# A change to a kernel

A Trainium2 kernel in raw Bass. Each change is traced through the code before it is run; then its result is given, and at the end why.

## The inputs

From the reference program:

~~~python
D_MODEL = 1024
BATCH = 1
SEQ = 512
DEPTH = 2
DA_HEADS = 4
DA_QK = 64
DA_V = 2 * DA_QK
DA_WIDTH = DA_HEADS * DA_V
ROPE_DIM = DA_QK // 4
ROPE_THETA = 500000.0
Q_BLOCK = 128
SC_WIDTH = 256
SC_CONV = 3
S5_WIDTH = 256
S5_GROUP = 16
S5_GROUPS = S5_WIDTH // S5_GROUP
S5_STATE = 64
M2_HEADS = 4
M2_HEAD_DIM = 64
M2_WIDTH = M2_HEADS * M2_HEAD_DIM
M2_GROUPS = 2
M2_STATE = 128
M2_CONV = 4
M2_CHUNK = 128
M2_XBC = M2_WIDTH + 2 * M2_GROUPS * M2_STATE
D_MIX = DA_WIDTH + SC_WIDTH + S5_WIDTH + M2_WIDTH
OFF_Q = 0
OFF_K = OFF_Q + DA_WIDTH
OFF_V = OFF_K + DA_WIDTH
OFF_SC = OFF_V + DA_WIDTH
OFF_S5 = OFF_SC + 3 * SC_WIDTH
OFF_M2Z = OFF_S5 + S5_WIDTH
OFF_M2XBC = OFF_M2Z + M2_WIDTH
OFF_M2DT = OFF_M2XBC + M2_XBC
D_PROJ = OFF_M2DT + M2_HEADS
D_FF = 2816
FFN_CONV = 3
EPS = 1e-6
kernel_name = "hybrid_parallel_heads_diffattn_shortconv_s5_ssd"
~~~

The reference program's inputs, by name, type and shape:

~~~text
x: float32 [1, 512, 1024]
ln1_g: float32 [2, 1024]
w_in: float32 [2, 1024, 3588]
qk_norm_g: float32 [2, 2, 64]
da_lambda: float32 [2, 4, 64]
subln_g: float32 [2, 128]
sc_conv_w: float32 [2, 3, 256]
s5_lam_re: float32 [2, 16, 64]
s5_lam_im: float32 [2, 16, 64]
s5_log_dt: float32 [2, 16]
s5_b_re: float32 [2, 16, 64, 16]
s5_b_im: float32 [2, 16, 64, 16]
s5_c_re: float32 [2, 16, 16, 64]
s5_c_im: float32 [2, 16, 16, 64]
s5_d: float32 [2, 256]
s5_w_glu: float32 [2, 256, 256]
s5_b_glu: float32 [2, 256]
m2_conv_w: float32 [2, 4, 768]
m2_conv_b: float32 [2, 768]
m2_dt_bias: float32 [2, 4]
m2_a_log: float32 [2, 4]
m2_d: float32 [2, 4]
m2_norm_g: float32 [2, 256]
w_out: float32 [2, 1280, 1024]
ln2_g: float32 [2, 1024]
ffn_w_gate: float32 [2, 1024, 2816]
ffn_w_up: float32 [2, 1024, 2816]
ffn_conv_w: float32 [2, 3, 2816]
ffn_w_down: float32 [2, 2816, 1024]
~~~

## The kernel

This version passes the check below. Parts that the changes do not touch are left out, as marked.

~~~python
from contextlib import ExitStack
import numpy as np
import concourse.bass as bass
from concourse import mybir
F32 = mybir.dt.float32
F32R = mybir.dt.float32r
BF16 = mybir.dt.bfloat16
ALU = mybir.AluOpType
ACT = mybir.ActivationFunctionType
AX = mybir.AxisListType.X
L = 2
D, T, P = 1024, 512, 128
KD = D // P
NQ = T // P
HEADS, QK = 4, 64
ROPE = 16
THETA = 500000.0
SJ, SH = 8, 32
M2H, M2P = 4, 64
FF, FHALF = 22, 11
MIXA, MIXB, MIXC, MIXD = 0, 4, 6, 8
MIXED = 10
KEARLY = MIXED - HEADS
STEPS = HEADS * NQ
TABLE_AT = [2, 5, 14, 16, 18, 20, 22, 24]
BESIDE = [3, 5, 7, 9, 11, STEPS - 1]
HEAD_BANK = [1, 1, 0, 6]
EPS = 1e-6
NIN = 28
FINE, COARSE = 32, 16
NT = FINE + COARSE
NEG = -1e30
INV2PI = float(np.float32(1 / (2 * np.pi)))
ROUND = float(1.5 * 2**23)
# ... lines 35 to 37 left out
PI_CAP = 3.1415925
# ... lines 39 to 42 left out
NCONST = _o
# ... lines 44 to 49 left out
NPAR = _o
# ... lines 51 to 55 left out
NPRE = _o
def build(nc, A):
    with ExitStack() as ctx:
        arena_end = [0]
        def sb(name, shape, dt=F32, at=None):
            size = int(np.prod(shape[1:])) * (2 if dt == BF16 else 4)
            size = -(-size // 32) * 32
            off = arena_end[0] if at is None else at
            if at is None:
                arena_end[0] += size
            offsets[name] = off
            return nc.alloc_sbuf_tensor_at(name, list(shape), dt, offset=base + off)
        def sem(name):
            return ctx.enter_context(nc.semaphore(name))
# ... lines 70 to 81 left out
        v = sb("v", [P, NQ, HEADS * P])
        xbc = sb("xbc", [P, 6, T], at=offsets["qk"])
        z = sb("z", [P, 2, T], at=offsets["qk"] + 6 * T * 4)
        xbt = sb("xbt", [P, NQ, 4, P], at=offsets["v"])
        u = sb("u", [P, 2, T])
        pad = sb("pad", [P, 2, 4 + T])
        G = sb("G", [P, 6, T])
# ... lines 89 to 96 left out
        def early(name, shape, dt=F32):
            t = sb(name, shape, dt, at=pre_end[0])
            pre_end[0] += -(-int(np.prod(shape[1:])) * 4 // 32) * 32
            return t
        pre = early("pre", [P, L, NPRE])
        ph0, kk0, lo0 = [early(n, [P, L * SJ, NT]) for n in ("phase", "turns", "phase_low")]
# ... lines 103 to 111 left out
        wglu = sb("wglu", [P, 2, 256])
        xds = sb("xds", [P, NQ - 1, M2H, M2P])
        s5im = sb("s5im", [P, T], at=offsets["xds"])
        hst = sb("hst", [P, NQ - 1, M2H, M2P])
        rot = sb("rot", [P, L, 2, SJ, NT])
        rho_all = sb("rho_all", [P, L, SJ])
# ... lines 118 to 121 left out
        cbf = sb("cbf", [P, 2, P], BF16)
        wdth = sb("wdth", [P, KD, M2H], F32R)
        wdtl = sb("wdtl", [P, KD, M2H], F32R)
        s16 = sb("s16", [P, 12, NQ * M2H])
        mlam_all = sb("mlam_all", [P, L])
        soft = sb("soft", [P, 2, 8])
        assert arena_end[0] <= arena_bytes, (arena_end[0], arena_bytes)
        bank = [ctx.enter_context(nc.psum_tensor(f"bank{b}", [P, T], F32)) for b in range(8)]
# ... lines 130 to 132 left out
        eps = cst[:, CONSTS["eps"]]
        adt = s16[:, 3, :]
        dve_bank = [sem(f"dve_bank{b}") for b in range(8)]
        act_bank = [sem(f"act_bank{b}") for b in range(8)]
        dve_free = [sem(f"dve_free{b}") for b in range(8)]
        act_free = [sem(f"act_free{b}") for b in range(8)]
        unit_done, unit_out, resid = sem("unit_done"), sem("unit_out"), sem("resid")
# ... lines 140 to 145 left out
        dve_own, pool_own = sem("dve_own"), sem("pool_own")
        par_ready, setup_exp, setup_exp_done, phase_ready, phase_sin = [
            sem(n) for n in ("par_ready", "setup_exp", "setup_exp_done", "phase_ready", "phase_sin")]
        xh_full, sq_full, sq_free, xk_ready, rms_ready = [
            sem(n) for n in ("xh_full", "sq_full", "sq_free", "xk_ready", "rms_ready")]
        wdt_ready, dt_ready, dt_abs, dt_exp, adt_ready = [
            sem(n) for n in ("wdt_ready", "dt_ready", "dt_abs", "dt_exp", "adt_ready")]
        conv_out, xbc_silu, decay_go, decay_exp, z_silu = [
            sem(n) for n in ("conv_out", "xbc_silu", "decay_go", "decay_exp", "z_silu")]
        xbt_ready, logs_ready, m2_exp, mix_ready, mix_read = [
            sem(n) for n in ("xbt_ready", "logs_ready", "m2_exp", "mix_ready", "mix_read")]
# ... lines 157 to 169 left out
        def counter():
            at = {}
            def nth(s, k=1):
                at[s.num] = at.get(s.num, 0) + k
                return at[s.num]
            return nth
        def chain(own):
            at = [0]
            def step(i):
                i.then_inc(own, 1)
                at[0] += 1
            def now():
                return at[0]
            return step, now
        def unit_out_of(l, s):
            return l * (NIN + 4 * FHALF) + s + 1
        def par_of(l, name, i=0, n=1):
            return par_all[:, l, PARAMS[name][0] + i:PARAMS[name][0] + i + n]
        G_FIRST, G_IN, G_OE, G_OL, G_GU, G_DN = (A["w_first"], KD * P), (A["w_in"], KD * P), \
            (A["w_oe"], KEARLY * P), (A["w_ol"], HEADS * P), \
            (A["w_gu"], KD * P), (A["w_dn"], FHALF * P)
        UNITS = []
# ... lines 192 to 197 left out
        COLS = [group[1] for group, _, _ in UNITS]
        def unit_bank(s):
            return s % 4 if 2 <= s <= 9 else s % 2
        blk = ctx.enter_context(nc.Block())
        @blk.sync
# ... lines 203 to 223 left out
        def _(pool):
            nth = counter()
            own, owned = chain(pool_own)
            tt = nc.gpsimd.tensor_tensor
            unit = iter(range(len(UNITS)))
            temp_free = []
            def low():
                g = next(unit)
                p, cols = g % 2, COLS[g]
                pool.wait_ge(wh_full, g + 1)
                if g >= 2:
                    pool.wait_ge(unit_done, g - 1)
                tt(wl[:, p, 0:cols], raw[:, p, 0:cols], wh[:, p, 0:cols].bitcast(F32),
                   ALU.subtract).then_inc(wl_full, 1)
            def table(l, j):
# ... lines 239 to 242 left out
                shape = [P, COARSE, FINE]
                cc, sc = [rot[:, l, i, j, FINE:NT].unsqueeze(2).broadcast_to(shape) for i in range(2)]
                cfn, sfn = [rot[:, l, i, j, 0:FINE].unsqueeze(1).broadcast_to(shape) for i in range(2)]
                cos, sin = [t[:, :] for t in tab[j % 2]]
                cos3, sin3, t3 = [t.rearrange("p (a b) -> p a b", a=COARSE) for t in (cos, sin, s5t[:, :])]
                tt(cos3, cc, cfn, ALU.mult)
                if temp_free:
                    pool.wait_ge(*temp_free.pop())
                own(tt(t3, sc, sfn, ALU.mult))
                pool.wait_ge(pool_own, owned())
                own(tt(cos, cos, s5t[:, :], ALU.subtract))
                tt(sin3, sc, cfn, ALU.mult)
                pool.wait_ge(pool_own, owned())
                own(tt(t3, cc, sfn, ALU.mult))
                pool.wait_ge(pool_own, owned())
                tt(sin, sin, s5t[:, :], ALU.add).then_inc(tab_full, 1)
                temp_free.append((tab_full, l * SJ + j + 1))
            def s5_imaginary(l, j):
                cs, sn = [t[:, :] for t in tab[j % 2]]
                pool.wait_ge(s5w_ready, nth(s5w_ready, 2))
                if j:
                    pool.wait_ge(s5_summed, l * SJ + j)
                tt(s5im[:, :], sB[:, :], sn, ALU.mult)
                pool.wait_ge(*temp_free.pop())
                tt(s5t[:, :], sD[:, :], cs, ALU.mult).then_inc(s5w_read, 1)
                pool.wait_ge(s5w_read, l * SJ + j + 1)
                tt(s5im[:, :], s5im[:, :], s5t[:, :], ALU.add).then_inc(s5im_ready, 1)
                temp_free.append((s5im_ready, l * SJ + j + 1))
            def output_matrix(l):
                cs = [P, SJ, SH]
                c_re, c_im = [cmat[:, l, i].rearrange("p (b c) -> p b c", b=SJ) for i in range(2)]
                f_re, f_im = [factors[:, i, l].unsqueeze(2).broadcast_to(cs) for i in range(2)]
                t = [G[:, 2 + i // 2, (i % 2) * SJ * SH:(i % 2 + 1) * SJ * SH].rearrange("p (a b) -> p a b", a=SJ)
                     for i in range(4)]
                tt(t[0], c_re, f_re, ALU.mult)
                own(tt(t[1], c_im, f_im, ALU.mult))
                tt(t[2], c_re, f_im, ALU.mult)
                own(tt(t[3], c_im, f_re, ALU.mult))
                pool.wait_ge(pool_own, owned())
                tt(cf[:, 0], t[0], t[1], ALU.add)
# ... lines 283 to 297 left out
        def _(pe):
# ... lines 299 to 302 left out
            number = iter(range(len(UNITS)))
            def claim(b, freed, k=1):
                if b in free_at:
                    pe.wait_ge(*free_at[b])
                if freed is xbc_silu:
                    raised(unit_out)
                free_at[b] = (freed, raised(freed, k))
            def unit(b, K, hi, lo, out, ready=None, within=None):
                g = next(number)
# ... lines 312 to 332 left out
            def units(n, K, hi, lo, out, ready=None):
                for i in range(n):
                    unit(i % 2, K, hi, lo, out, ready if i == 0 else None)
            def rms_sum():
                pe.wait_ge(sq_free, nth(sq_free, KD))
                claim(7, act_free[7])
                mm(bank[7][:, :], ones, ssum[:, :], start=True, stop=True).then_inc(act_bank[7], 1)
            def dt_rows():
                pe.wait_ge(wdt_ready, nth(wdt_ready))
                claim(5, dve_free[5])
                for n, (a, b) in enumerate(((wdth, xl), (wdth, xh), (wdtl, xh))):
                    for k in range(KD):
                        w = mm(bank[5][0:M2H, :], a[:, k, :], b[:, k, :], start=(n == k == 0),
                               stop=(n == 2 and k == KD - 1))
                w.then_inc(dve_bank[5], 1)
            def dt_turn():
                pe.wait_ge(dve_free[5], raised(dve_free[5], 0))
                claim(5, dve_free[5])
                for t in range(NQ):
                    w = nc.tensor.transpose(bank[5][:, t * M2H:(t + 1) * M2H], G[0:M2H, 5, t * P:(t + 1) * P],
                                            ident[0:M2H, 0:M2H])
                w.then_inc(dve_bank[5], 1)
            def s5_in(l, j):
                if j == 0:
                    pe.wait_ge(unit_out, unit_out_of(l, 1))
                    pe.wait_ge(mats_full, 32 * (l + 1))
                    pe.wait_ge(cf_ready, nth(cf_ready))
                r = SH * (j % 4)
                for c in range(2):
                    claim(2 + c, (s5x_ready, dve_free[3])[c])
                    mm(bank[2 + c][:, :], bmat[r:r + SH, c, j // 4, :],
                       u[r:r + SH, j // 4, :], start=True, stop=True).then_inc(dve_bank[2 + c], 1)
            def s5_out(j):
                r = SH * (j % 4)
                if j % 4 == 0:
                    claim(6, y_ready)
                pe.wait_ge(s5x_ready, nth(s5x_ready))
                mm(bank[6][r:r + SH, :], cf[:, 0, j, :], sE[:, :], start=True, stop=False).then_inc(s5x_read, 1)
                pe.wait_ge(s5im_ready, nth(s5im_ready))
                mm(bank[6][r:r + SH, :], cf[:, 1, j, :], s5im[:, :], start=False, stop=True).then_inc(s5_summed, 1)
            def s5_glu():
                pe.wait_ge(gelu_done, nth(gelu_done, 2))
                for i in range(2):
                    claim(i, glu_full)
                    for k in range(2):
                        w = mm(bank[i][:, :], wglu[:, k, i * P:(i + 1) * P], u[:, k, :], start=(k == 0), stop=(k == 1))
                    w.then_inc(act_bank[i], 1)
            def m2_sums():
                pe.wait_ge(adt_ready, nth(adt_ready))
                claim(7, dve_free[7])
                mm(bank[7][:, 0:16], tri, adt, start=True, stop=True)
                mm(bank[7][:, 16:32], ones, adt, start=True, stop=True).then_inc(dve_bank[7], 1)
            def m2_turn(t):
                b = (4, 7)[t % 2]
                claim(b, dve_free[b])
                for i in range(4 if t < NQ - 1 else 2):
                    w = nc.tensor.transpose(bank[b][:, i * P:(i + 1) * P], xbc[:, i, t * P:(t + 1) * P], ident)
                w.then_inc(dve_bank[b], 1)
            def m2_states(t):
                pe.wait_ge(xbt_ready, nth(xbt_ready))
                if t % 2 == 0:
                    claim(5, dve_free[5])
                for g in range(2):
                    c = (2 * (t % 2) + g) * P
                    w = mm(bank[5][:, c:c + P], xbt[:, t, 2 + g, :],
                           xds[:, t, 2 * g:2 * g + 2, :].rearrange("p h c -> p (h c)"), start=True, stop=True)
                if t:
                    w.then_inc(dve_bank[5], 1)
            def m2_scores(g):
                claim(7, dve_free[7])
                for t in range(NQ):
                    c = slice(t * P, (t + 1) * P)
                    w = mm(bank[7][:, c], xbc[:, 2 + g, c], xbc[:, 4 + g, c], start=True, stop=True)
                w.then_inc(dve_bank[7], 1)
            def m2_decays(h):
                claim(4, m2_exp)
                for t in range(NQ):
                    c = slice(t * P, (t + 1) * P)
                    w = mm(bank[4][:, c], adt[:, t * M2H + h:t * M2H + h + 1].broadcast_to([P, P]), tri,
                           start=True, stop=True)
                w.then_inc(dve_bank[4], 1)
# ... lines 414 to 428 left out
            def m2_norm():
                claim(7, act_free[7])
                for i in range(2):
                    pe.wait_ge(m2sq_ready, nth(m2sq_ready))
                    w = mm(bank[7][:, :], ones, xbc[:, 2 + i, :], start=(i == 0), stop=(i == 1))
                w.then_inc(act_bank[7], 1)
            def qk_mean(t):
                pe.wait_ge(sqk_ready, nth(sqk_ready))
                claim(4, act_free[4])
                mm(bank[4][:, :], block1, G[:, 2, :], start=True, stop=True).then_inc(act_bank[4], 1)
                claim(5, qk_done)
                mm(bank[5][:, :], permg[:, t % 2, :], G[:, t % 2, :], start=True, stop=True).then_inc(dve_bank[5], 1)
            def v_turn(l, h):
                pe.wait_ge(unit_out, unit_out_of(l, NIN - HEADS + h))
                claim(4, v_ready)
                for t in range(NQ):
                    w = nc.tensor.transpose(bank[4][:, t * P:(t + 1) * P], G[:, h % 2, t * P:(t + 1) * P], ident)
                w.then_inc(act_bank[4], 1)
# ... lines 447 to 461 left out
            def turn(n):
                pe.wait_ge(probs_ready, nth(probs_ready))
                claim(4, probs_turned)
                for k in range(n % NQ + 1):
                    w = nc.tensor.transpose(bank[4][:, k * P:(k + 1) * P], G[:, 2 * (n % 2), k * P:(k + 1) * P], ident)
                w.then_inc(act_bank[4], 1)
            def attend(n):
                h, q = n // NQ, n % NQ
                if q == 0:
                    claim(5, head_copied)
                pe.wait_ge(probs_turned, nth(probs_turned))
                for k in range(q + 1):
                    w = mm(bank[5][:, q * P:(q + 1) * P], v[:, k, h * P:(h + 1) * P],
                           G[:, 4 + n % 2, k * P:(k + 1) * P], start=(k == 0), stop=(k == q))
                if q == NQ - 1:
                    w.then_inc(dve_bank[5], 1)
            def head_sum(b):
                pe.wait_ge(osq_ready, nth(osq_ready))
                claim(b, head_ln)
                mm(bank[b][:, :], ones, pad[:, 0, 4:4 + T], start=True, stop=True).then_inc(act_bank[b], 1)
            pe.wait_ge(par_ready, 1)
            early_hi, early_lo = mh[:, MIXB:MIXED, :], ml[:, MIXB:MIXED, :]
            for l in range(L):
# ... lines 485 to 488 left out
                def beside(s):
                    if s == 6:
                        m2_sums()
                    if s == 11:
                        m2_apply(0)
                for s in range(2, NIN):
                    unit(unit_bank(s), KD, xh, xl, xbc_silu if 2 <= s <= 7 else unit_out,
                         within=lambda: beside(s - 1))
                    if s == 2:
                        dt_turn()
                    if s == 7:
                        pe.wait_ge(xbc_silu, 6 * l + 4)
                        m2_turn(0)
                        m2_turn(1)
# ... lines 503 to 505 left out
                    if s == 9:
                        m2_decays(0)
                        pe.wait_ge(xbc_silu, 6 * l + 6)
                        m2_states(0)
                        m2_states(1)
# ... lines 511 to 575 left out
        def _(act):
# ... lines 577 to 580 left out
            def prep(n=1):
                for _ in range(n):
                    g = next(unit)
                    p, cols = g % 2, COLS[g]
                    act.wait_ge(raw_full[p], 16 * (g // 2 + 1))
                    if g >= 2:
                        act.wait_ge(wh_free, g - 1)
                    fn(wh[:, p, 0:cols], raw[:, p, 0:cols], ACT.Copy).then_inc(wh_full, 1)
            def norm_tile(l, k, gain, arrived=None):
                n, p = next(normed), k % 2
                if arrived is None:
                    act.wait_ge(resid, nth(resid))
                elif k % (KD // 2) == 0:
                    act.wait_ge(*arrived[2 * k // KD])
                fn(xh[:, k, :], x[:, k, :], ACT.Copy, scale=par_of(l, gain, k)).then_inc(xh_full, 1)
                if n >= 2:
                    act.wait_ge(sq_free, n - 1)
                fn(G[:, p, :], x[:, k, :], ACT.Square).then_inc(sq_full, 1)
            logged = counter()
            def rsqrt_mean(out, b, n, done):
                fn(out, bank[b][:, :], ACT.Ln, scale=1.0 / n, bias=eps).then_inc(act_free[b], 1)
                act.wait_ge(act_free[b], logged(act_free[b]))
                fn(out, out, ACT.Exp, scale=-0.5).then_inc(done, 1)
            def ln_exp_tables():
                nc.scalar.preload_act_table_set("natural_log_exp_and_others")
            def rms():
                ln_exp_tables()
                act.wait_ge(act_bank[7], nth(act_bank[7]))
                rsqrt_mean(rbc[:, :], 7, D, rms_ready)
            def emit(tile, buf):
                act.wait_ge(em_full, nth(em_full))
                fn(mh[:, tile, :], buf, ACT.Copy).then_inc(em_high, 1)
# ... lines 613 to 619 left out
            norm_tile(0, 0, "g1", x_in)
            prep()
            norm_tile(0, 1, "g1", x_in)
            prep()
            for k in range(2, KD):
                norm_tile(0, k, "g1", x_in)
            act.wait_ge(phase_ready, 1)
            for l in range(L):
                fn(rot[:, l, 1].rearrange("p a b -> p (a b)"),
                   ph0[:, l * SJ:(l + 1) * SJ, :].rearrange("p a b -> p (a b)"), ACT.Sin)
            fn(kk0[:].rearrange("p a b -> p (a b)"), ph0[:].rearrange("p a b -> p (a b)"), ACT.Sin,
               scale=0.5).then_inc(phase_sin, 1)
            for l in range(L):
                fn(s16[:, 8, 0:M2H], par_of(l, "alog", 0, M2H), ACT.Exp)
                prep()
                rms()
                def m2_head(h):
                    act.wait_ge(logs_ready, nth(logs_ready))
                    fn(m2buf[h % 2][0], m2buf[h % 2][0], ACT.Exp)
                    fn(m2buf[h % 2][1], bank[4][:, :], ACT.Exp).then_inc(m2_exp, 1)
                def m2_square(i):
                    act.wait_ge(yz_ready, nth(yz_ready))
                    fn(xbc[:, 2 + i, :], xbc[:, i, :], ACT.Square).then_inc(m2sq_ready, 1)
                def qk_square(t):
                    act.wait_ge(unit_out, unit_out_of(l, 16 + t))
                    fn(G[:, 2, :], G[:, t % 2, :], ACT.Square).then_inc(sqk_ready, 1)
                def s5_copy(j):
                    for k, (out, b) in enumerate(((sD, 2), (sB, 3))):
                        act.wait_ge(s5_scanned, nth(s5_scanned))
                        if j and k == 0:
                            act.wait_ge(s5w_read, l * SJ + j)
                        fn(out[:, :], bank[b][:, :], ACT.Copy).then_inc(s5w_ready, 1)
                def gelu(i):
                    act.wait_ge(y_ready, nth(y_ready))
                    fn(u[:, i, :], u[:, i, :], ACT.Gelu_apprx_tanh).then_inc(gelu_done, 1)
                    ln_exp_tables()
                def v_copy(h):
                    act.wait_ge(act_bank[4], nth(act_bank[4]))
                    fn(v[:, :, h * P:(h + 1) * P], bank[4][:, :].rearrange("p (t c) -> p t c", t=NQ),
                       ACT.Copy).then_inc(v_ready, 1)
                for s in range(1, NIN):
                    prep()
                    if s == 2:
                        act.wait_ge(dt_abs, nth(dt_abs))
                        fn(s16[:, 1, :], s16[:, 1, :], ACT.Exp, scale=-1.0).then_inc(dt_exp, 1)
                    if 2 <= s <= 7:
                        act.wait_ge(conv_out, nth(conv_out))
                        fn(xbc[:, s - 2, :], bank[unit_bank(s)][:, :], ACT.Silu).then_inc(xbc_silu, 1)
                    if s == 6:
                        act.wait_ge(decay_go, nth(decay_go))
                        fn(s16[:, 6, :], s16[:, 6, :], ACT.Exp)
                        fn(s16[:, 7, :], s16[:, 5, :], ACT.Exp).then_inc(decay_exp, 1)
                    if 8 <= s <= 9:
                        act.wait_ge(unit_out, unit_out_of(l, s))
                        fn(z[:, s - 8, :], z[:, s - 8, :], ACT.Silu).then_inc(z_silu, 1)
                    if s == 9:
                        ln_exp_tables()
                        m2_head(0)
                    if 11 <= s <= 13:
                        m2_head(s - 10)
                    if s == 12:
                        m2_square(0)
                    if s == 14:
                        emit(MIXB, G[:, 4, :])
                        m2_square(1)
                    if s == 15:
                        emit(MIXB + 1, G[:, 5, :])
                    if s == 16:
                        act.wait_ge(act_bank[7], nth(act_bank[7]))
                        rsqrt_mean(z[:, 0, :], 7, 2 * P, m2_rms)
                    if s == 17:
                        for i in range(2):
                            emit(MIXD + i, xbc[:, 4 + i, :])
                    if 17 <= s <= 24:
                        act.wait_ge(act_bank[4], nth(act_bank[4]))
                        rsqrt_mean(G[:, 3 + (s - 17) % 2, :], 4, QK, qk_rms)
                    if 16 <= s <= 23:
                        qk_square(s - 16)
                    if s == 10 or s >= 14 and s % 2 == 0:
                        s5_copy(0 if s == 10 else (s - 12) // 2)
                    if s >= 25:
                        v_copy(s - 25)
                    if s == 21:
                        gelu(0)
                def exps(n):
                    w, s = (n % NQ + 1) * P, n % 2
                    for c in range(2):
                        act.wait_ge(exp_go, nth(exp_go))
                        fn(G[:, 2 * s + c, 0:w], bank[(2, 3, 6, 7)[2 * s + c]][:, 0:w], ACT.Exp,
                           bias=soft[:, s, c:c + 1], accum_out=soft[:, s, 2 + c:3 + c]).then_inc(exp_done, 1)
                def head_square():
                    act.wait_ge(head_copied, nth(head_copied))
                    fn(pad[:, 0, 4:4 + T], ssum[:, :], ACT.Square).then_inc(osq_ready, 1)
                def head_log(b):
                    act.wait_ge(act_bank[b], nth(act_bank[b]))
                    fn(rbc[:, :], bank[b][:, :], ACT.Ln, scale=1.0 / P, bias=eps).then_inc(head_ln, 1)
                def head_rms(h):
                    act.wait_ge(head_ln, l * HEADS + h + 1)
                    fn(rbc[:, :], rbc[:, :], ACT.Exp, scale=-0.5).then_inc(onorm_done, 1)
# ... lines 719 to 721 left out
                for n in range(STEPS):
# ... lines 723 to 729 left out
                    if n == 0:
                        for i, gate in enumerate((sA, sB)):
                            act.wait_ge(act_bank[i], nth(act_bank[i]))
                            fn(gate[:, :], bank[i][:, :], ACT.Sigmoid, bias=par_of(l, "bglu", i)).then_inc(glu_full, 1)
                        ln_exp_tables()
                    if n == 1:
# ... lines 736 to 758 left out
                def ffn_tile(i, first):
                    if not first:
                        prep()
                    act.wait_ge(g_ready, nth(g_ready))
                    fn(G[:, 1, :], G[:, 0, :], ACT.Silu).then_inc(g_silu, 1)
                    prep()
                    act.wait_ge(h_ready, nth(h_ready))
                    fn(mh[:, i, :], G[:, 3, :], ACT.Copy).then_inc(h_high, 1)
# ... lines 767 to 779 left out
        def _(dve):
            nth = counter()
            own, owned = chain(dve_own)
            tt, ts, stt = nc.vector.tensor_tensor, nc.vector.tensor_scalar, nc.vector.scalar_tensor_tensor
            copy = nc.vector.tensor_copy
            MUL, ADD, SUB = ALU.mult, ALU.add, ALU.subtract
            outs, sums = counter(), counter()
            freed = counter()
            def flat(ap):
                return ap.rearrange("p a b -> p (a b)")
            def after(i):
                own(i)
                dve.wait_ge(dve_own, owned())
            def norm_tile(l, k, gain, summed):
                dve.wait_ge(xh_full, nth(xh_full))
                stt(xl[:, k, :], x[:, k, :], par_of(l, gain, k), xh[:, k, :].bitcast(F32), MUL, SUB).then_inc(xk_ready, 1)
                dve.wait_ge(sq_full, nth(sq_full))
                if k:
                    dve.wait_ge(sq_free, summed - 1)
                tt(ssum[:, :], ssum[:, :], G[:, k % 2, :], ADD).then_inc(sq_free, 1)
            def scaled(out, b):
                dve.wait_ge(unit_done, nth(unit_done))
                tt(out, bank[b][:, :], rbc[:, :], MUL).then_inc(unit_out, 1)
                return outs(unit_out)
            def taps(out, p, weights, bias=None):
                n = len(weights)
                if bias is None:
                    after(ts(out, pad[:, p, 4:4 + T], weights[n - 1], None, MUL))
                else:
                    after(ts(out, pad[:, p, 4:4 + T], weights[n - 1], bias, MUL, ADD))
                for k in range(1, n - 1):
                    after(stt(out, pad[:, p, 4 - k:4 - k + T], weights[n - 1 - k], out, MUL, ADD))
                return stt(out, pad[:, p, 5 - n:5 - n + T], weights[0], out, MUL, ADD)
            def taps_in_bank(b, p, weights, bias):
                n, out = len(weights), bank[b][:, :]
                after(ts(out, pad[:, p, 4:4 + T], weights[n - 1], bias, MUL, ADD))
                for k in range(1, n - 1):
                    after(stt(out, pad[:, p, 4 - k:4 - k + T], weights[n - 1 - k], out, MUL, ADD))
                stt(out, pad[:, p, 5 - n:5 - n + T], weights[0], out, MUL, ADD).then_inc(conv_out, 1)
            def emit_low(tile, buf):
                dve.wait_ge(em_high, nth(em_high))
                tt(ml[:, tile, :], buf, mh[:, tile, :].bitcast(F32), SUB).then_inc(mixed_ready, 1)
            def residual(o, p):
                dve.wait_ge(unit_done, nth(unit_done))
                tt(x[:, o, :], x[:, o, :], bank[p][:, :], ADD).then_inc(resid, 1)
            def finish_x(l, gain):
                after(nc.vector.memset(ssum[:, :], 0.0))
                residual(0, 0)
                for k in range(KD - 1):
                    residual(k + 1, 1 - k % 2)
                    norm_tile(l, k, gain, sums(sq_free))
                norm_tile(l, KD - 1, gain, sums(sq_free))
            def parameters(l):
                w = par_of(l, "wdt", 0, KD * M2H)
                copy(flat(wdth[:]), w)
                ts(par_of(l, "subg"), par_of(l, "subg"), par_of(l, "oneml"), None, MUL)
                after(ts(par_of(l, "qkg"), par_of(l, "qkg"), QK ** -0.5, None, MUL))
                tt(flat(wdtl[:]), w, flat(wdth[:]).bitcast(F32), SUB).then_inc(wdt_ready, 1)
                for i in range(2):
                    ts(permg[:, i, :], perm, par_of(l, "qkg", i), None, MUL)
            def dt_scaled():
                dve.wait_ge(dve_bank[5], nth(dve_bank[5]))
                tt(G[0:M2H, 5, :], bank[5][0:M2H, :], rbc[0:M2H, :], MUL).then_inc(dve_free[5], 1)
                freed(dve_free[5])
            def m2_dt(l):
                a, e = [s16[:, i, :] for i in (0, 1)]
                by_head = [P, NQ, M2H]
                dve.wait_ge(dve_bank[5], nth(dve_bank[5]))
                tt(a.rearrange("p (a b) -> p a b", a=NQ), bank[5][:, 0:16].rearrange("p (a b) -> p a b", a=NQ),
                   par_of(l, "dtb", 0, M2H).unsqueeze(1).broadcast_to(by_head), ADD).then_inc(dve_free[5], 1)
                dve.wait_ge(dve_free[5], freed(dve_free[5]))
                stt(e, a, -1.0, a, MUL, ALU.max).then_inc(dt_abs, 1)
                own(ts(a, a, 0.0, None, ALU.max))
            def m2_log():
                e, s, sq, rec = [s16[:, i, :] for i in (1, 2, 9, 11)]
                dve.wait_ge(dt_exp, nth(dt_exp))
                after(ts(rec, e, 2.0, None, ADD))
                after(nc.vector.reciprocal(rec, rec))
                after(tt(s, e, rec, MUL))
                own(tt(sq, s, s, MUL))
            def m2_series():
                sq, q = [s16[:, i, :] for i in (9, 10)]
                dve.wait_ge(dve_own, owned())
                after(ts(q, sq, 1.0 / 17, None, MUL))
                for c in (15, 13, 11, 9, 7, 5, 3):
                    after(stt(q, q, 1.0 / c, sq, ADD, MUL))
            def m2_steps():
                a, s, q = [s16[:, i, :] for i in (0, 2, 10)]
                by_head = [P, NQ, M2H]
                dve.wait_ge(dve_own, owned())
                after(stt(q, q, 1.0, s, ADD, MUL))
                after(stt(a, q, 2.0, a, MUL, ADD))
                stt(adt.rearrange("p (a b) -> p a b", a=NQ), a.rearrange("p (a b) -> p a b", a=NQ), -1.0,
                    s16[:, 8, 0:M2H].unsqueeze(1).broadcast_to(by_head), MUL, MUL).then_inc(adt_ready, 1)
            def reduced(ph, extra, k):
                if extra is not None:
                    after(tt(k, ph, extra, ADD))
                after(ts(k, ph if extra is None else k, INV2PI, ROUND, MUL, ADD))
                after(ts(k, k, ROUND, None, SUB))
                for c in (C1, C2, C3):
                    after(stt(ph, k, -c, ph, MUL, ADD))
                if extra is not None:
                    after(tt(ph, ph, extra, ADD))
            dt, r, F, _, th, thl, nre, nim, m2, inv, a, b, c, d, k = [s8[:, i] for i in range(15)]
            lre, lim = pre[:, :, PRE["lre"]], pre[:, :, PRE["lim"]]
            ph, kk, lo = [flat(t[:]) for t in (ph0, kk0, lo0)]
            def s5_angles():
                copy(dt, pre[:, :, PRE["ldt"]])
                for l in range(L):
                    dal = pre[:, l, PRE["dal"]].rearrange("p (a b c) -> p a b c", a=2, b=2)
                    after(tt(lprod[:, :, :], dal[:, :, 0, :], dal[:, :, 1, :], MUL))
                    w = nc.vector.tensor_reduce(lam2[:, l, :], lprod[:, :, :], AX, ADD)
                    after(w) if l + 1 < L else w.then_inc(setup_exp, 1)
                tt(m2, lre, lre, MUL)
                after(tt(a, lim, lim, MUL))
                after(tt(m2, m2, a, ADD))
                own(nc.vector.reciprocal(inv, m2))
                dve.wait_ge(setup_exp_done, 1)
                tt(th, lim, dt, MUL)
                tt(r, lre, dt, MUL)
                after(tt(mlam_all[:, :], lam2[:, :, 1], lam2[:, :, 0], SUB))
                after(tt(mlam_all[:, :], mlam_all[:, :], pre[:, :, PRE["linit"]].rearrange("p a b -> p (a b)"), SUB))
                reduced(th, None, k)
            def s5_phases():
                th_flat = th.rearrange("p a b -> p (a b)")
                thl_flat = thl.rearrange("p a b -> p (a b)")
                after(copy(thh[:, :], th_flat))
                after(tt(thl_flat, th_flat, thh[:, :].bitcast(F32), SUB))
                shape = [P, L * SJ, NT]
                st3 = pre[:, 0, PRE["steps"]].unsqueeze(1).broadcast_to(shape)
                tt(ph0[:, :, :], thh[:, :].bitcast(F32).unsqueeze(2).broadcast_to(shape), st3, MUL)
                after(tt(lo0[:, :, :], thl_flat.unsqueeze(2).broadcast_to(shape), st3, MUL))
                reduced(ph, lo, kk)
                ts(ph, ph, PI_CAP, -PI_CAP, ALU.min, ALU.max).then_inc(phase_ready, 1)
            def s5_decay(part):
                if part == 0:
                    after(ts(r, r, -100.0, 1.0 / 1024, ALU.max, MUL))
                    after(ts(F, r, 1.0 / 5, 1.0, MUL, ADD))
                    for n in (4, 3, 2):
                        after(tt(F, F, r, MUL))
                        after(ts(F, F, 1.0 / n, 1.0, MUL, ADD))
                    own(tt(F, F, r, MUL))
                elif part <= 5:
                    for _ in range(2):
                        dve.wait_ge(dve_own, owned())
                        own(stt(F, F, 2.0, F, ADD, MUL))
            def s5_values():
                dve.wait_ge(dve_own, owned())
                ts(rho_all[:, :, :], F, 1.0, None, ADD)
                after(tt(lo, kk, kk, MUL))
                lo4 = lo0[:].rearrange("p (l j) n -> p l j n", l=L)
                for l in range(L):
                    w = ts(rot[:, l, 0], lo4[:, l], -2.0, 1.0, MUL, ADD)
                after(w)
                tt(nre, F, rot[:, :, 0, :, 1], MUL)
                after(stt(nim, F, 1.0, rot[:, :, 1, :, 1], ADD, MUL))
                after(stt(nre, lo4[:, :, :, 1], -2.0, nre, MUL, ADD))
                tt(a, nre, lre, MUL)
                tt(b, nim, lim, MUL)
# ... lines 939 to 946 left out
            def s5_scan(l, j):
# ... lines 948 to 953 left out
                re, im = bank[2][:, :], bank[3][:, :]
                own(tt(a5, re, cs, MUL))
                own(tt(c5, im, cs, MUL))
                dve.wait_ge(dve_own, owned() - 1)
                own(tt(re, re, sn, MUL))
                dve.wait_ge(dve_own, owned() - 1)
                own(tt(im, im, sn, MUL))
                dve.wait_ge(dve_own, owned() - 1)
                own(tt(re, c5, re, SUB))
                dve.wait_ge(dve_own, owned() - 1)
                own(tt(im, a5, im, ADD))
                decay = rho_all[:, l, j:j + 1].broadcast_to([P, T])
                dve.wait_ge(dve_own, owned() - 1)
                nc.vector.tensor_tensor_scan(re, decay, re, 0.0, MUL, ADD).then_inc(s5_scanned, 1)
                dve.wait_ge(dve_own, owned())
                nc.vector.tensor_tensor_scan(im, decay, im, 0.0, MUL, ADD).then_inc(s5_scanned, 1)
            def s5_back(l, j):
                cs, sn = [t[:, :] for t in tab[j % 2]]
                re, im = bank[2][:, :], bank[3][:, :]
                dve.wait_ge(s5w_ready, 2 * (l * SJ + j + 1))
                tt(a5, im, cs, MUL).then_inc(dve_free[3], 1)
                w = tt(re, re, sn, MUL)
                if j < SJ - 2:
# ... lines 977 to 983 left out
            def s5_finish(l, i):
                dve.wait_ge(s5_summed, l * SJ + 4 * (i + 1))
                stt(u[:, i, :], u[:, i, :], par_of(l, "s5d", i), bank[6][:, :], MUL, ADD).then_inc(y_ready, 1)
            def m2_sums():
                dve.wait_ge(dve_bank[7], nth(dve_bank[7]))
                copy(flat(s16[:, 4:6, :]), bank[7][:, 0:32]).then_inc(dve_free[7], 1)
                dve.wait_ge(dve_free[7], freed(dve_free[7]))
                tt(s16[:, 6, :], s16[:, 5, :], s16[:, 4, :], SUB).then_inc(decay_go, 1)
            def m2_weights():
                dve.wait_ge(decay_exp, nth(decay_exp))
                own(tt(s16[:, 6, :], s16[:, 6, :], s16[:, 0, :], MUL))
            hs = [P, M2H, M2P]
            def m2_turned(t):
                b, hc = (4, 7)[t % 2], slice(t * M2H, (t + 1) * M2H)
                dve.wait_ge(dve_bank[b], nth(dve_bank[b]))
                xt = bank[b][:, 0:2 * P].rearrange("p (h c) -> p h c", h=M2H)
                xdt = xbt[:, t, 0:2, :].rearrange("p a b -> p (a b)").rearrange("p (h c) -> p h c", h=M2H)
                if t < NQ - 1:
                    copy(flat(xbt[:, t, 2:4, :]), bank[b][:, 2 * P:4 * P])
                    dve.wait_ge(dve_own, owned())
                    tt(xds[:, t], xt, s16[:, 6, hc].unsqueeze(2).broadcast_to(hs), MUL).then_inc(xbt_ready, 1)
                tt(xdt, xt, s16[:, 0, hc].unsqueeze(2).broadcast_to(hs), MUL).then_inc(dve_free[b], 1)
                freed(dve_free[b])
            def m2_state(t):
                if t != 1:
                    dve.wait_ge(dve_bank[5], nth(dve_bank[5]))
                o = 2 * P * (t % 2)
                st = bank[5][:, o:o + 2 * P].rearrange("p (h c) -> p h c", h=M2H)
                if t == 0:
                    after(copy(hst[:, 0], st))
                else:
                    cd = s16[:, 7, t * M2H:(t + 1) * M2H].unsqueeze(2).broadcast_to(hs)
                    after(tt(hst[:, t], hst[:, t - 1], cd, MUL))
                    tt(hst[:, t], hst[:, t], st, ADD).then_inc(dve_free[5], 1)
                    n = freed(dve_free[5])
                    if t == 1:
                        dve.wait_ge(dve_free[5], n)
            def m2_logs(l, h):
                if h == 0:
                    dve.wait_ge(xbc_silu, 6 * (l + 1))
                if h >= 2:
                    dve.wait_ge(mix_read, l * M2H + h - 1)
                dve.wait_ge(dve_bank[4], nth(dve_bank[4]))
                logs = m2buf[h % 2][0]
                for t in range(NQ):
                    w = stt(logs[:, t * P:(t + 1) * P], bank[4][:, t * P:(t + 1) * P],
                            s16[:, 4, t * M2H + h:t * M2H + h + 1], cap, SUB, ALU.min)
                w.then_inc(logs_ready, 1)
            def m2_mix(h):
                dve.wait_ge(m2_exp, nth(m2_exp))
                if h % 2 == 0:
                    dve.wait_ge(dve_bank[7], nth(dve_bank[7]))
                e, ec = m2buf[h % 2]
                w = tt(e, e, bank[7][:, :], MUL)
                if h % 2:
                    w.then_inc(dve_free[7], 1)
                    freed(dve_free[7])
                tt(ec, ec, xbc[:, 4 + h // 2, :], MUL).then_inc(mix_ready, 1)
            def m2_pair(l, i):
                dve.wait_ge(mix_read, l * M2H + 2 * i + 2)
                after(stt(bank[5][:, :], xbc[:, i, :], par_of(l, "m2d", i), bank[5][:, :], MUL, ADD))
                if i == 0:
                    dve.wait_ge(z_silu, 2 * (l + 1))
                tt(xbc[:, i, :], bank[5][:, :], z[:, i, :], MUL).then_inc(yz_ready, 1)
            def sc_product(i):
                n = scaled(pad[:, i, 4:4 + T], i)
                dve.wait_ge(unit_out, n)
                after(tt(pad[:, i, 4:4 + T], pad[:, i, 4:4 + T], G[:, 4 + i, :], MUL))
            def sc_conv(l, i):
                dve.wait_ge(dve_own, owned())
                own(taps(G[:, 4 + i, :], i, [par_of(l, "scw", 3 * i + k) for k in range(3)]))
            def sc_gate(i):
                n = scaled(G[:, 0, :], i)
                dve.wait_ge(unit_out, n)
                tt(G[:, 4 + i, :], G[:, 0, :], G[:, 4 + i, :], MUL).then_inc(em_full, 1)
            def qk_finish(l, t):
                p, q = t % 2, qk[:, t, :]
                own(stt(q, G[:, p, :], par_of(l, "qkg", p), cosT, MUL, MUL))
                dve.wait_ge(dve_bank[5], nth(dve_bank[5]))
                after(tt(bank[5][:, :], bank[5][:, :], sinT, MUL))
                after(tt(bank[5][:, :], q, bank[5][:, :], ADD))
                dve.wait_ge(qk_rms, nth(qk_rms))
                tt(q, bank[5][:, :], G[:, 3 + p, :], MUL).then_inc(qk_done, 1)
            def maxima(n):
                s, w = n % 2, (n % NQ + 1) * P
                banks = (2, 3, 6, 7)[2 * s:2 * s + 2]
                for c, b in enumerate(banks):
                    dve.wait_ge(dve_bank[b], nth(dve_bank[b]))
                    nc.vector.tensor_reduce(soft[:, s, c:c + 1], bank[b][:, 0:w], AX, ALU.max,
                                            negate=True).then_inc(exp_go, 1)
            def combine(l, n):
                s, w = n % 2, (n % NQ + 1) * P
                dve.wait_ge(exp_done, nth(exp_done, 2))
                after(nc.vector.reciprocal(soft[:, s, 4:6], soft[:, s, 2:4]))
                after(ts(G[:, 2 * s + 1, 0:w], G[:, 2 * s + 1, 0:w], soft[:, s, 5:6], mlam_all[:, l:l + 1], MUL, MUL))
                stt(G[:, 2 * s, 0:w], G[:, 2 * s, 0:w], soft[:, s, 4:5], G[:, 2 * s + 1, 0:w],
                    MUL, ADD).then_inc(probs_ready, 1)
            def head_out(l, h):
                if h:
                    dve.wait_ge(mixed_ready, l * MIXED + KEARLY + h)
                dve.wait_ge(dve_bank[5], nth(dve_bank[5]))
                copy(ssum[:, :], bank[5][:, :]).then_inc(head_copied, 1)
            def head_emit(l, h):
                dve.wait_ge(onorm_done, nth(onorm_done))
                stt(ssum[:, :], ssum[:, :], par_of(l, "subg"), rbc[:, :], MUL, MUL).then_inc(em_full, 1)
                emit_low(MIXA + h, ssum[:, :])
            def ffn_tile(l, half, i):
                n = scaled(pad[:, 0, 4:4 + T], 0)
                w0 = half * FHALF * 3
                dve.wait_ge(unit_out, n)
                taps(G[:, 0, :], 0, [par_of(l, "ffw", i * 3 + (w0 + k)) for k in range(3)]).then_inc(g_ready, 1)
                n = scaled(G[:, 2, :], 1)
                dve.wait_ge(g_silu, nth(g_silu))
                dve.wait_ge(unit_out, n)
                tt(G[:, 3, :], G[:, 1, :], G[:, 2, :], MUL).then_inc(h_ready, 1)
                dve.wait_ge(h_high, nth(h_high))
                tt(ml[:, i, :], G[:, 3, :], mh[:, i, :].bitcast(F32), SUB).then_inc(hid_ready, 1)
            own(nc.vector.memset(pad[:, :, :], 0.0))
            dve.wait_ge(pre_loaded, 16)
            s5_angles()
# ... lines 1104 to 1118 left out
            for l in range(L):
# ... lines 1120 to 1123 left out
                for s in range(2, NIN):
                    if 2 <= s <= 7:
                        n = scaled(pad[:, s % 2, 4:4 + T], unit_bank(s))
                        if s == 2:
                            m2_dt(l)
# ... lines 1129 to 1132 left out
                        dve.wait_ge(unit_out, n)
                        taps_in_bank(unit_bank(s), s % 2, [par_of(l, "m2w", 4 * (s - 2) + k) for k in range(4)],
                                     par_of(l, "m2b", s - 2))
                    if s == 4:
                        m2_steps()
# ... lines 1138 to 1180 left out
                    if s == 16:
                        dve.wait_ge(m2_rms, nth(m2_rms))
                        for i in range(2):
                            stt(xbc[:, 4 + i, :], xbc[:, i, :], par_of(l, "m2g", i), z[:, 0, :],
                                MUL, MUL).then_inc(em_full, 1)
                    if s == 17:
                        for i in range(2):
                            emit_low(MIXD + i, xbc[:, 4 + i, :])
                    if 17 <= s <= 24:
                        qk_finish(l, s - 17)
# ... lines 1191 to 1241 left out
def constants():
# ... lines 1243 to 1260 left out
    c[:, CONSTS["eps"]] = EPS
    return c, np.stack([cos, sin], axis=1).astype(np.float32)
def layout(inp):
    def units(w, first_k=0, K=None):
        K = w.shape[1] // P if K is None else K
        w = w[:, first_k * P:(first_k + K) * P].reshape(L, K, P, -1, P)
        return np.ascontiguousarray(w.transpose(0, 3, 2, 1, 4)).reshape(L, -1, P, K * P)
    w = inp["w_in"]
    a, b, c = 512, 1024, 1536
    sc, s5, z, xbc, dt = 1536, 2304, 2560, 2816, 3584
    order = [w[:, :, s5:z], w[:, :, xbc:dt], w[:, :, z:xbc], w[:, :, sc + 256:sc + 512], w[:, :, sc + 512:s5],
             w[:, :, sc:sc + 256]]
    for h in range(HEADS):
# ... lines 1274 to 1279 left out
    def put(name, value):
        o, n = PARAMS[name]
        par[:, :, o:o + n] = np.broadcast_to(value, (L, P, n)).transpose(1, 0, 2)
    def tiled(p):
        return p.reshape(L, -1, P).transpose(0, 2, 1)
    put("g1", tiled(inp["ln1_g"]))
    put("g2", tiled(inp["ln2_g"]))
    put("qkg", np.tile(inp["qk_norm_g"], (1, 1, 2)).transpose(0, 2, 1))
# ... lines 1288 to 1291 left out
    def states(p):
        return p.reshape(L, SJ, P).transpose(0, 2, 1)
    put("s5d", tiled(inp["s5_d"]))
    put("bglu", tiled(inp["s5_b_glu"]))
    put("m2w", inp["m2_conv_w"].reshape(L, 4, 6, P).transpose(0, 3, 2, 1).reshape(L, P, 24))
    put("m2b", tiled(inp["m2_conv_b"]))
    put("dtb", inp["m2_dt_bias"][:, None, :])
    put("alog", inp["m2_a_log"][:, None, :])
    put("m2d", tiled(np.repeat(inp["m2_d"], M2P, axis=1)))
    put("m2g", tiled(inp["m2_norm_g"]))
    put("ffw", inp["ffn_conv_w"].reshape(L, 3, FF, P).transpose(0, 3, 2, 1).reshape(L, P, 3 * FF))
    put("wdt", w[:, :, dt:].reshape(L, KD, P, M2H).transpose(0, 2, 1, 3).reshape(L, P, KD * M2H))
    pre = np.zeros((P, L, NPRE), np.float32)
    pre[:, :, PRE["lre"]] = states(inp["s5_lam_re"]).transpose(1, 0, 2)
# ... lines 1306 to 1322 left out
    wglu = inp["s5_w_glu"].reshape(L, 2, P, 256).transpose(0, 2, 1, 3).reshape(L, P, 512)
    return {
        "x": inp["x"].reshape(T, KD, P).transpose(2, 1, 0), "par": par, "pre": pre, "cst": constant, "rotary": rotary,
        "w_first": w_first, "w_in": np.ascontiguousarray(w_in[:, 2:]),
# ... lines 1327 to 1329 left out
def kernel(**inputs):
    import concourse.bacc as bacc
    from concourse.bass_utils import run_bass_kernel_spmd as run
    arrays = layout({k: np.asarray(a) for k, a in inputs.items()})
    arrays = {f"in_{k}": np.ascontiguousarray(a) for k, a in arrays.items()}
    nc = bacc.Bacc("TRN2", target_bir_lowering=False, num_devices=1)
    A = {k[3:]: nc.dram_tensor(k, a.shape, mybir.dt.from_np(a.dtype), kind="ExternalInput").ap()
         for k, a in arrays.items()}
    A["out"] = nc.dram_tensor("out_x", (P, KD, T), F32, kind="ExternalOutput").ap()
    build(nc, A)
    out = run(nc, [arrays], core_ids=[0]).results[0]["out_x"]
    return np.ascontiguousarray(out.transpose(2, 1, 0)).reshape(1, T, D)
~~~

## The check

Each version is built for the chip and then run in the instruction-level simulator with its race detector on. The run must end, and the outputs must be finite and agree with the reference within bounds. A version can fail by a data race, a semaphore race, a deadlock, NaN or inf, wrong values, a read of memory that it has not written, or a refusal by the build. The simulator fills memory that was never written with NaN and refuses most reads of bytes that still belong to an earlier tile.

## Change 1, to the kernel above

~~~diff
--- before.py
+++ after.py
@@ -662,10 +662,10 @@
                     if s == 2:
                         act.wait_ge(dt_abs, nth(dt_abs))
                         fn(s16[:, 1, :], s16[:, 1, :], ACT.Exp, scale=-1.0).then_inc(dt_exp, 1)
-                    if 2 <= s <= 7:
+                    if 3 <= s <= 8:
                         act.wait_ge(conv_out, nth(conv_out))
-                        fn(xbc[:, s - 2, :], bank[unit_bank(s)][:, :], ACT.Silu).then_inc(xbc_silu, 1)
-                    if s == 6:
+                        fn(xbc[:, s - 3, :], bank[unit_bank(s - 1)][:, :], ACT.Silu).then_inc(xbc_silu, 1)
+                    if s == 7:
                         act.wait_ge(decay_go, nth(decay_go))
                         fn(s16[:, 6, :], s16[:, 6, :], ACT.Exp)
                         fn(s16[:, 7, :], s16[:, 5, :], ACT.Exp).then_inc(decay_exp, 1)
@@ -841,34 +841,40 @@
                 dve.wait_ge(dve_bank[5], nth(dve_bank[5]))
                 tt(G[0:M2H, 5, :], bank[5][0:M2H, :], rbc[0:M2H, :], MUL).then_inc(dve_free[5], 1)
                 freed(dve_free[5])
+            def small(i):
+                return bank[5][:, 32 + 16 * i:48 + 16 * i]
             def m2_dt(l):
-                a, e = [s16[:, i, :] for i in (0, 1)]
+                a, e, raw_dt = s16[:, 0, :], s16[:, 1, :], small(0)
                 by_head = [P, NQ, M2H]
                 dve.wait_ge(dve_bank[5], nth(dve_bank[5]))
-                tt(a.rearrange("p (a b) -> p a b", a=NQ), bank[5][:, 0:16].rearrange("p (a b) -> p a b", a=NQ),
-                   par_of(l, "dtb", 0, M2H).unsqueeze(1).broadcast_to(by_head), ADD).then_inc(dve_free[5], 1)
-                dve.wait_ge(dve_free[5], freed(dve_free[5]))
-                stt(e, a, -1.0, a, MUL, ALU.max).then_inc(dt_abs, 1)
-                own(ts(a, a, 0.0, None, ALU.max))
+                for out in (a, raw_dt):
+                    w = tt(out.rearrange("p (a b) -> p a b", a=NQ), bank[5][:, 0:16].rearrange("p (a b) -> p a b", a=NQ),
+                           par_of(l, "dtb", 0, M2H).unsqueeze(1).broadcast_to(by_head), ADD)
+                after(w)
+                stt(e, raw_dt, -1.0, a, MUL, ALU.max).then_inc(dt_abs, 1)
+                dve.wait_ge(dt_abs, l + 1)
+                own(ts(a, raw_dt, 0.0, None, ALU.max))
             def m2_log():
-                e, s, sq, rec = [s16[:, i, :] for i in (1, 2, 9, 11)]
+                e, s, sq, rec = s16[:, 1, :], s16[:, 2, :], s16[:, 9, :], small(1)
                 dve.wait_ge(dt_exp, nth(dt_exp))
                 after(ts(rec, e, 2.0, None, ADD))
                 after(nc.vector.reciprocal(rec, rec))
-                after(tt(s, e, rec, MUL))
-                own(tt(sq, s, s, MUL))
+                tt(s, e, rec, MUL)
+                after(tt(rec, e, rec, MUL))
+                own(tt(sq, rec, s, MUL))
             def m2_series():
-                sq, q = [s16[:, i, :] for i in (9, 10)]
+                sq, q = s16[:, 9, :], small(2)
                 dve.wait_ge(dve_own, owned())
                 after(ts(q, sq, 1.0 / 17, None, MUL))
                 for c in (15, 13, 11, 9, 7, 5, 3):
                     after(stt(q, q, 1.0 / c, sq, ADD, MUL))
             def m2_steps():
-                a, s, q = [s16[:, i, :] for i in (0, 2, 10)]
+                a, s, q = s16[:, 0, :], s16[:, 2, :], small(2)
                 by_head = [P, NQ, M2H]
                 dve.wait_ge(dve_own, owned())
                 after(stt(q, q, 1.0, s, ADD, MUL))
-                after(stt(a, q, 2.0, a, MUL, ADD))
+                stt(a, q, 2.0, a, MUL, ADD).then_inc(dve_free[5], 1)
+                dve.wait_ge(dve_free[5], freed(dve_free[5]))
                 stt(adt.rearrange("p (a b) -> p a b", a=NQ), a.rearrange("p (a b) -> p a b", a=NQ), -1.0,
                     s16[:, 8, 0:M2H].unsqueeze(1).broadcast_to(by_head), MUL, MUL).then_inc(adt_ready, 1)
             def reduced(ph, extra, k):
~~~

### Trace

1. The diff, hunk by hunk.
- ACT loop: the Silu of a conv result moves one iteration later (`3 <= s <= 8`, target `xbc[:, s - 3, :]`, source `bank[unit_bank(s - 1)]`); the decay exps move from s == 6 to s == 7. Touched: banks 0 to 3, `conv_out`, `xbc_silu`, `decay_go`, `decay_exp`.
- `small(i)`: a new view of bank 5, columns 32+16i to 48+16i.
- `m2_dt`: biased dt is written twice, to `a` and to `small(0)`; `dve_free[5]` is no longer raised here; a new wait on `dt_abs`.
- `m2_log`: `rec` moves to `small(1)`; one more product overwrites `rec`.
- `m2_series`, `m2_steps`: `q` moves to `small(2)`; the `dve_free[5]` increment moves here.

2. Silu indices. Before, s = 2, 4, 7 gave xbc 0, 2, 5 from banks 2, 0, 3. Now s = 3 gives xbc 0 from `unit_bank(2)` = 2, s = 5 gives xbc 2 from `unit_bank(4)` = 0, s = 8 gives xbc 5 from `unit_bank(7)` = 3. Each takes one `conv_out`, in DVE's order, so the nth one matches its bank. There are six trips and six increments per layer.

3. Can the late Silu deadlock with PE? In layer 0 two preps come before the loop over l and one before s = 1, so the prep at s handles g = s+2 and waits `wh_free >= s+1`, read here as unit s being done with its weights. At s = 3, ACT needs unit 3, which uses bank 3 and does not await xbc_silu of this layer. Unit 6 claims bank 2 and awaits the first Silu. That is at ACT s = 3, after unit 3 only. Unit 7 awaits the second (ACT s = 4), unit 8 the third (s = 5, needs unit 5), unit 9 the fourth (s = 6, needs unit 6). No cycle closes.

4. Explicit PE waits. After unit 7: `pe.wait_ge(xbc_silu, 6 * l + 4)`; the fourth comes at ACT s = 6, which needs unit 6 and `conv_out` 4. After unit 9: `pe.wait_ge(xbc_silu, 6 * l + 6)`; the sixth comes at ACT s = 8, which needs unit 8. Both are satisfiable. The wait counts do not depend on the ACT iteration, so `m2_turn` still reads finished rows 0 to 3.

5. Decay exps. PE's `m2_sums` runs within unit 7 (`beside(s - 1)` with s = 7) and raises `dve_bank[7]`; DVE's `m2_sums` raises `decay_go`. ACT at s = 7 first needs unit 7 and `conv_out` 5 (conv of s = 6). Might DVE sit in `m2_weights` on `decay_exp` before giving conv_out 5? The call site is left out; but its input `decay_go` already depended on unit 7, and only a call ahead of the taps of iteration 6 would close a cycle. A call after those taps, or anywhere in iteration 7, is safe: ACT s = 7 wants nothing of conv 7. ACT s = 8 needs unit 8; before it PE passes `m2_turn(0)` and `m2_turn(1)`, the latter claiming bank 7 after DVE's `m2_sums` copy. No dependence on ACT s = 8 there.

6. Do later readers of xbc stay ordered? `m2_logs` waits `xbc_silu, 6 * (l + 1)` on DVE before `m2_mix` reads rows 4 and 5. Banks 2 and 3 are claimed by `s5_in` through free_at, whose entries are the fifth and sixth `xbc_silu`; unit 10 claims bank 0 through unit_out of unit 8. PE lines after s == 7 are partly left out (503 to 505), so a scores call there cannot be inspected.

7. Bank 5 ownership. PE: `dt_rows` claims with dve_free[5] count 1, `dt_turn` waits 1 and claims with count 2. The next printed claim is `m2_states(0)` after unit 9, which waits count 2. The second increment is now on `stt(a, q, 2.0, a, MUL, ADD)` in `m2_steps`, DVE s == 4. So PE cannot enter bank 5 while `small` is live. Units use banks 0 to 3, and ACT never names bank 5. No bank conflict here.

8. Does `freed` agree? `dt_scaled` makes it 1, and `m2_steps` calls `freed` once, 2; `m2_dt` no longer does. With the two later `m2_state` increments, layer 0 ends at 4; layer 1 gives 5, 6. PE claims raise the same totals: dt_rows, dt_turn, m2_states(0), m2_states(2). The wait in `m2_steps` is exactly its own increment.

9. `m2_dt` hazards. The two `tt` read columns 0:16 and write `a` and columns 32:48, disjoint. `after(w)` waits only the second; is the first complete? The Trainium skill's TensorE page calls VectorE strict FIFO, and an engine-attached increment fires at completion, so the second's completion covers the earlier one; the skill does warn that a read-after-write with no semaphore is unsafe, but one is present. `stt(e, raw_dt, -1.0, a, MUL, ALU.max)` gives |a|. Then `dve.wait_ge(dt_abs, l + 1)`: one increment per layer, so the value is 1 then 2, and the overwrite of `a` follows its read.

10. Operand rules. The Trainium skill's PSUM page allows VectorE one PSUM tensor input and 4-byte writes. The inputs are (bank5, par), (raw_dt, a), (e, rec), (rec, s), (q, sq), (q, s), (q, a): never two from PSUM. The product `tt(sq, rec, s)` is why `rec` was made a copy of s. All are F32, starting at partition 0.

11. `m2_log`: `tt(s, e, rec)` then `after(tt(rec, e, rec))`. The second overwrites what the first reads. Is that ordered? Both run on one in-order engine, at identical elements, and the second itself reads `rec` before its own write; the following op does not start until the pipe empties, by the VectorE page. Both new values equal e/(e+2); `sq` = s² as before, after a wait covering both.

12. Series and steps. q starts as sq/17 in columns 64:80, seven in-place steps each waited, then (q+1)·s, then a = 2q + a. `a` from `own(ts(a, raw_dt, ...))` is covered by later own waits. Same arithmetic. Every `small` view is written on all 128 partitions before its read: small(0) by tt, small(1) by ts, small(2) by ts. Column 80 is inside 512.

13. ACT side of dt: at s = 2 it awaits `dt_abs`, from DVE iteration 2 after `dt_turn`, which follows unit 2; ACT has only needed unit 2 by then. It reads `e` in SBUF only. `dt_exp` comes no later than before, so `m2_log` is not starved.

14. Weighing. No printed line gives a fault. The riskiest new access is the use of bank 5 columns 32:80 by DVE until `m2_steps`, closed by the moved `.then_inc(dve_free[5], 1)` against the claim in `m2_states(0)`. Remaining doubt is in unprinted call sites of `m2_weights` and PE's s == 8 work, and in the back-to-back overwrite of `rec`. The forecast is a pass.

Verdict before the run: it passes the check (chance of passing: 86 in 100).

### Result

The version passed the check.

## Why change 1 passed

A near version failed with a data race:

~~~text
RaceCondition: Single-core race (core 0)
WRITE(s16_102) without proper synchronization with prior op READ(s16_102) which is DVE instruction #97, but this WRITE is only synchronized with DVE instructions through #96.
Prior Instruction I-9989 : DVE TensorScalarPtr wait:S[dve_own]>=52 out=[dt.float32@s16_102_set+16:[[192, 128], [1, 16]]] in=[dt.float32@bank5_set+32:[[512, 128], [1, 16]], -1, dt.float32@s16_102_set:[[192, 128], [1, 16]]] op0=AluOpType.mult reverse0=False op1=AluOpType.max reverse1=False apply_transpose=False is_tensor_scalar_addr=False is_scalar_tensor_tensor=True is_tensor_tensor_scan=False negate_second_output=False  update:S[dt_abs]++1
[cut]
~~~

From that version to this one:

~~~diff
--- before.py
+++ after.py
@@ -853,4 +853,5 @@
                 after(w)
                 stt(e, raw_dt, -1.0, a, MUL, ALU.max).then_inc(dt_abs, 1)
+                dve.wait_ge(dt_abs, l + 1)
                 own(ts(a, raw_dt, 0.0, None, ALU.max))
             def m2_log():
~~~

The place most likely to break is `a` in `m2_dt`. `stt(e, raw_dt, -1.0, a, MUL, ALU.max)` reads `a`, and `own(ts(a, raw_dt, 0.0, None, ALU.max))` then overwrites it without reading it. The added `dve.wait_ge(dt_abs, l + 1)` holds that write until the read has completed: `dt_abs` rises once per layer, to 1 and then 2.

The near version lacks only this line. Its message gives the read as the `TensorScalarPtr` that takes `s16_102_set` and raises `dt_abs`, with a write to `s16_102` synchronized only through DVE #96, while the read is #97. The writer is not printed; it is likely the `ts` into `a`. The rule comes from the message: DVE program order alone did not cover this overwrite.

The passing kernel had the same pair without a wait, but there the writer was `ts(a, a, 0.0, None, ALU.max)`, which reads the same elements it writes. That in-place form is likely what the detector accepted. The unwaited `tt(s, e, rec, MUL)` followed by `tt(rec, e, rec, MUL)` has the same form and also passed.

Bank 5 is held by the increment moved into `m2_steps`. In layer 0 it gives count 2, which `m2_states(0)` awaits.

On a chip. No chip run of this version is shown, and a pass in the simulator leaves that open.

The trace in hindsight. Step 9 decided it, closing the overwrite of `a` with the `dt_abs` wait.

Step 11 is false in "the following op does not start until the pipe empties": the Trainium skill's VectorE page adds that an op that is not held starts earlier. In-place form is the likelier reason.

Step 10 is false in "is why `rec` was made a copy of s": under the rule it cites, `tt(sq, s, s, MUL)`, both inputs in SBUF, was already legal.

The counts in steps 3, 7 and 8 recount correctly for the printed lines. Step 5 rested on the left-out call of `m2_weights`, and step 6 on left-out PE lines. The pass settles both doubts, and that about `rec`, for the simulator only.

To carry over. When an in-place Vector operation is changed to take its input from another buffer, check the preceding Vector reader of its destination: the overwrite may now need a wait that covers that reader's completion, or an explicit drain.
